# A change to a kernel

A Trainium2 kernel in raw Bass. Each change is traced through the code before it is run; then its result is given, and at the end why.

## The inputs

From the reference program:

~~~python
D_MODEL = 2048
BATCH = 1
SEQ = 256
DEPTH = 1
D_FF = 5632
CONV_WIDTH = 1024
CONV_K = 3
N_HEADS = 16
N_KV = 4
GROUP = N_HEADS // N_KV
HEAD_DIM = 64
ATTN_WIDTH = N_HEADS * HEAD_DIM
MIX_WIDTH = CONV_WIDTH + ATTN_WIDTH
KV_WIDTH = N_KV * HEAD_DIM
CMP_BLOCK = 32
CMP_STRIDE = 16
CMP_HIDDEN = 256
SLC_BLOCK = 64
SLC_TOPK = 16
N_LOCAL = 2
WINDOW = 512
Q_BLOCK = 128
N_GATES = 3
ROPE_THETA = 10000.0
EPS = 1e-6
NEG = -1e30
FORCE = 1e9
IN_WIDTH = 3 * CONV_WIDTH + ATTN_WIDTH + 6 * KV_WIDTH + N_GATES * N_HEADS
kernel_name = "hybrid_conv_nsa_macaron"
_drawn_inputs = setup_inputs
def setup_inputs(seed: int = 0) -> dict:
    key = jax.random.key(seed)
    ks = jax.random.split(key, 24)
    f32 = jnp.float32
    nrm = lambda k, shape, scale: (jax.random.normal(k, shape, f32) * scale)
    gain = lambda k, n: 1.0 + 0.02 * jax.random.normal(k, (DEPTH, n), f32)
    L = DEPTH
    return {
        "x": jax.random.normal(ks[0], (BATCH, SEQ, D_MODEL), f32),
        "ffn1_norm": gain(ks[1], D_MODEL),
        "ffn1_wg": nrm(ks[2], (L, D_MODEL, D_FF), D_MODEL ** -0.5),
        "ffn1_wu": nrm(ks[3], (L, D_MODEL, D_FF), D_MODEL ** -0.5),
        "ffn1_wd": nrm(ks[4], (L, D_FF, D_MODEL), D_FF ** -0.5),
        "mix_norm": gain(ks[5], D_MODEL),
        "w_in": nrm(ks[6], (L, D_MODEL, IN_WIDTH), D_MODEL ** -0.5),
        "conv_w": nrm(ks[7], (L, CONV_K, CONV_WIDTH), CONV_K ** -0.5),
        "cmp_k_w1": nrm(ks[8], (L, CMP_BLOCK, HEAD_DIM, CMP_HIDDEN), (CMP_BLOCK * HEAD_DIM) ** -0.5),
        "cmp_k_w2": nrm(ks[9], (L, CMP_HIDDEN, HEAD_DIM), CMP_HIDDEN ** -0.5),
        "cmp_k_pe": nrm(ks[10], (L, CMP_BLOCK, HEAD_DIM), 0.1),
        "cmp_v_w1": nrm(ks[11], (L, CMP_BLOCK, HEAD_DIM, CMP_HIDDEN), (CMP_BLOCK * HEAD_DIM) ** -0.5),
        "cmp_v_w2": nrm(ks[12], (L, CMP_HIDDEN, HEAD_DIM), CMP_HIDDEN ** -0.5),
        "cmp_v_pe": nrm(ks[13], (L, CMP_BLOCK, HEAD_DIM), 0.1),
        "conv_out_norm": gain(ks[14], CONV_WIDTH),
        "attn_out_norm": gain(ks[15], ATTN_WIDTH),
        "w_out": nrm(ks[16], (L, MIX_WIDTH, D_MODEL), MIX_WIDTH ** -0.5),
        "ffn2_norm": gain(ks[17], D_MODEL),
        "ffn2_wg": nrm(ks[18], (L, D_MODEL, D_FF), D_MODEL ** -0.5),
        "ffn2_wu": nrm(ks[19], (L, D_MODEL, D_FF), D_MODEL ** -0.5),
        "ffn2_wd": nrm(ks[20], (L, D_FF, D_MODEL), D_FF ** -0.5),
        "final_norm": 1.0 + 0.02 * jax.random.normal(ks[21], (D_MODEL,), f32),
    }
def setup_inputs(seed=0):
    import zlib
    import numpy as np
    out = dict(_drawn_inputs(seed))
    spreads = {}
    factors = {'ffn1_norm': 5.03,
     'cmp_k_pe': 5.458,
     'conv_out_norm': 5.827,
     'attn_out_norm': 5.85,
     'ffn2_norm': 8.0,
     'final_norm': 2.747}
    for name, (base, spread) in spreads.items():
        noise = np.random.default_rng([zlib.crc32(name.encode()), seed]).standard_normal(out[name].shape)
        drawn = base * np.exp(spread * noise) if base else spread * noise
        out[name] = __import__('jax').numpy.asarray(drawn.astype(out[name].dtype))
    for name, factor in factors.items():
        out[name] = (out[name] * factor).astype(out[name].dtype)
    return out
~~~

## The kernel

This version passes the check below. Parts that the changes do not touch are left out, as marked.

~~~python
import concourse.bass as bass
from concourse import mybir
from contextlib import ExitStack
F32 = mybir.dt.float32
F32R = mybir.dt.float32r
BF16 = mybir.dt.bfloat16
ALU = mybir.AluOpType
ACT = mybir.ActivationFunctionType
AX = mybir.AxisListType
P = 128
TOK = 256
NT = TOK // P
DM = 2048
FF = 5632
CH = 512
KD = DM // P
KF = FF // P
NFC = FF // CH
NDC = DM // CH
# ... lines 20 to 36 left out
PARTN = [6, 5]
# ... lines 38 to 146 left out
RS_FFN1, RS_MIX, RS_CONV, RS_ATT, RS_FFN2, RS_FINAL = range(6)
# ... lines 148 to 184 left out
def count(c, i=None, per=0):
    return c if i is None else i * per + c
def build_program(nc, a, out):
    USE, EXTRA, seen = mixer_banks()
    X_USE = {4: (0, NDC, seen[4]), 5: (0, NDC, seen[5])}
    def operand_use(which, b, n):
        return X_USE[4 + b][which] + n
    rows = lambda w: w.rearrange("(k p) n -> p k n", p=P)
    wg = [rows(a["ffn1_wg"][0]), rows(a["ffn2_wg"][0])]
    wu = [rows(a["ffn1_wu"][0]), rows(a["ffn2_wu"][0])]
    wd = [rows(a["ffn1_wd"][0]), rows(a["ffn2_wd"][0])]
    w_in = rows(a["w_in"][0])
    w_out = rows(a["w_out"][0])
    w1 = [a[f"cmp_{n}_w1"][0].rearrange("(k l) d f -> (l d) k f", l=2) for n in "kv"]
    w2 = [a[f"cmp_{n}_w2"][0].rearrange("(k p) d -> p k d", p=P) for n in "kv"]
    x_in = a["x"][0].rearrange("(t p) d -> p t d", p=P)
    y_out = out[0].rearrange("(t p) d -> p t d", p=P)
    x_parked = nc.dram_tensor("x_parked", (NT, P, DM), F32, kind="Internal").ap().rearrange("t p d -> p t d")
    at = [(nc.sbuf_base + 63) // 64 * 64]
    limit = nc.sbuf_usable_end
    def sb(name, shape, dt=F32):
        size = 2 if dt == BF16 else 4
        for n in shape[1:]:
            size *= n
        t = nc.alloc_sbuf_tensor_at(name, shape, dt, offset=at[0])
        at[0] += (size + 31) // 32 * 32
        assert at[0] <= limit, (name, at[0], limit)
        return t
    consts = sb("consts", [P, NCONST])
    vec_rows = sb("vec_rows", [P, P])
    vecs = sb("vecs", [P, NVEC])
    ident_b = sb("ident_b", [P, P], BF16)
    causal_b = sb("causal_b", [P, 2, P], BF16)
    cmask_b = sb("cmask_b", [P, NT, HEADS, NCP], BF16)
    w2k = sb("w2k", [P, 2, 2, HD])
    w2v = sb("w2v", [P, 2, HD])
    ssq = sb("ssq", [P, 6, NT, NDC])
    var = sb("var", [P, 6, NT])
    rs = sb("rs", [P, 6, NT])
    junk = sb("junk", [P, CH], BF16)
    x_at = at[0]
    x = sb("x", [P, NT, DM])
    raw = sb("raw", [P, SLOTS, GK, CH])
    w_hi = sb("w_hi", [P, SLOTS, GK, CH], F32R)
    w_lo = sb("w_lo", [P, SLOTS, GK, CH], F32R)
    h_at = at[0]
    hT_hi = sb("hT_hi", [P, KD, TOK], F32R)
    hT_lo = sb("hT_lo", [P, KD, TOK], F32R)
    zone = at[0]
    at[0] = h_at
    g_fin = sb("g_fin", [P, DM])
    at[0] = h_at + 4 * KD * TOK
    y_fin = sb("y_fin", [P, NT, DM])
    at[0] = zone
    guT_hi = sb("guT_hi", [P, 4 * PARTN[0], TOK], F32R)
    guT_lo = sb("guT_lo", [P, 4 * PARTN[0], TOK], F32R)
    wt_hi = sb("wt_hi", [P, 4, CH], F32R)
    wt_at = at[0]
    wt_lo = sb("wt_lo", [P, 4, CH], F32R)
# ... lines 244 to 249 stand in the diff
    gu = sb("gu", [P, NT, CH])
    sq_at = at[0]
    gu_sq = sb("gu_sq", [P, NT, CH])
    gu_raw = sb("gu_raw", [P, NT, QB, CH // QB])
    at[0] = wt_at
    wt = sb("wt", [P, 4, CH])
    at[0] = gs_at
    gs = sb("gs", [P, QUADS[0], 4, P])
    at[0] = hs_at
    hs = sb("hs", [P, 3, 4, P])
# ... lines 260 to 266 stand in the diff
    kv_at = at[0]
    p_kv = sb("p_kv", [P, NT, 2, KV, 2, HD])
    p_h = sb("p_h", [P, NT, CONV])
    p_b = sb("p_b", [P, NT, CONV])
    u_at = at[0]
    uT = sb("uT", [P, CT, TOK + 2])
    blk_at = at[0]
    pT_hi = sb("pT_hi", [P, GRP, CH], F32R)
    pT_lo = sb("pT_lo", [P, GRP, CH], F32R)
    k_at = at[0]
    k_hi = sb("k_hi", [P, KV, 2, TOK], F32R)
    k_lo = sb("k_lo", [P, KV, 2, TOK], F32R)
    prob_at = at[0]
    prob = sb("prob", [P, 2, GRP, CH])
    scr = sb("scr", [P, CONV])
    hid = scr[:, :].rearrange("p (a n) -> p a n", a=2)
    shifted = sb("shifted", [P, 2, P])
    pc = sb("pc", [P, NT, HEADS, NCP])
    den = sb("den", [P, NT, HEADS, 3])
    mins = sb("mins", [P, 2 * HEADS, 2])
    sums = sb("sums", [P, 2 * HEADS, 2])
    gate = sb("gate", [P, NT, HEADS, 3])
    cmin = sb("cmin", [P, NT, HEADS])
    csum = sb("csum", [P, NT, HEADS])
    top = at[0]
    yT = p_q[:, :, :].rearrange("p t (k m) -> p (t k) m", m=TOK)
    blk_f = p_b[:, :, :].rearrange("p t (k m) -> p (t k) m", m=P)
    kvd = p_h[:, :, :].rearrange("p t (v j d) -> p t v j d", v=2, j=KV)
    kT2 = uT[:, :, 0:TOK].rearrange("p (v j) t -> p v j t", v=2)
    at[0] = x_at
    q_st = sb("q_st", [P, HEADS // 2, 2, TOK], F32R)
    at[0] = kv_at
    v_st = sb("v_st", [P, NT, 2, KV, 2, HD], F32R)
    at[0] = blk_at
    p_kvc = sb("p_kvc", [P, NT, CH])
    at[0] = blk_at
    blk_st = sb("blk_st", [P, KD, 2, 2, KV * NCP], F32R)
    at[0] = blk_at
    aT_hi = sb("aT_hi", [P, CT, TOK], F32R)
    aT_lo = sb("aT_lo", [P, CT, TOK], F32R)
    at[0] = k_at
    ycT_hi = sb("ycT_hi", [P, CT, TOK], F32R)
    ycT_lo = sb("ycT_lo", [P, CT, TOK], F32R)
    at[0] = prob_at
    w_gate = sb("w_gate", [P, KD, NG])
    wg_st = sb("wg_st", [P, KD, 2, NG], F32R)
    gT = sb("gT", [P, TOK])
    at[0] = prob_at
    k_rot = sb("k_rot", [P, NT, 2, KV * HD])
    at[0] = prob_at + 8 * CONV
    qT = sb("qT", [P, 8, TOK])
    at[0] = prob_at
    att_sq = sb("att_sq", [P, CT, TOK])
    at[0] = u_at
    hidkT = sb("hidkT", [P, 2, KV * NCP])
    hidvT = sb("hidvT", [P, 2, KV, GRP, NCP])
    kcT = sb("kcT", [P, 2, 2, NCP])
    vcb = sb("vcb", [P, 2, GRP, HD])
    pcT = sb("pcT", [P, NT, 2, P])
    assert at[0] <= blk_at
    at[0] = top
# ... lines 328 to 336 left out
    with ctx:
# ... lines 338 to 371 left out
        gu_moved = sem("gu_moved")
# ... lines 373 to 379 left out
        hs_full = sem("hs_full")
# ... lines 381 to 605 left out
        def _(pe):
# ... lines 607 to 662 left out
            def job(c, n, hi, lo, pair, i=None, per=0, after={}, before={}, ends=True, start=0):
                for j in range(start, n):
# ... lines 665 to 667 left out
                    for f in after.get(j, ()):
# ... lines 669 to 714 left out
            def x_operand(which, j):
                pe.wait_ge(free[4 + j % 2], operand_use(which, j % 2, j // 2) + 1)
# ... lines 717 to 724 left out
            def ffn(f):
# ... lines 726 to 734 left out
                for p, (kind, q) in enumerate(FIRST):
                    if kind in (GATE, UP) and q not in ready:
                        x_operand(which, q)
# ... lines 738 to 782 left out
                def down(part):
# ... lines 784 to 787 left out
                    late = [g for g, (_, _, _, q) in enumerate(order) if q >= 2 * PARTN[part] - 2][0]
                    pe.wait_ge(silu_done, 2 * chunks_done)
                    pe.wait_ge(gu_lo, chunks_done - 1)
                    for g, (h, p, kind, q) in enumerate(order):
                        if g == late:
# ... lines 793 to 999 left out
            def mixer():
                after = {}
                def put(c, *fs):
                    after.setdefault(c, []).extend(fs)
# ... lines 1004 to 1029 left out
                for (job, j), c in AT.items():
                    n = job[-1]
                    if job[0] == "in":
# ... lines 1033 to 1038 left out
                        if n == 0:
                            x_operand(1, j)
# ... lines 1041 to 1062 left out
                    for f in after.get(c, ()):
# ... lines 1064 to 1071 left out
        def _(act):
# ... lines 1073 to 1080 left out
            def vectors():
# ... lines 1082 to 1096 left out
            def job(c, n, i=None, per=0, after={}, start=0):
                for j in range(start, n):
                    hi(c + j, i, per)
                    for f in after.get(j, ()):
# ... lines 1101 to 1109 left out
            def x_operand(which, n, b=None):
                vec0 = (V_FFN1, V_MIX, V_FFN2)[which]
                for b in range(2) if b is None else (b,):
                    scaled_operand(hT_hi, 4 * n + 2 * b, vec0, [(4 + b, operand_use(which, b, n))])
# ... lines 1114 to 1122 left out
            def root(phase):
                act.wait_ge(var_done, phase + 1)
                act.activation(var[:, phase, :], var[:, phase, :], ACT.Sqrt).then_inc(root_done, 1)
# ... lines 1126 to 1130 left out
                s = c % SLOTS
                act.wait_ge(landed[s], landed_value(c, i, CHUNK_SLOTS))
                act.wait_ge(group_done, count(c - SLOTS + 1, i, CHUNK_SLOTS))
                act.activation(w_hi[:, s, 1, :], raw[:, s, 1, :], ACT.Copy).then_inc(hi_ready, 1)
            def slot(f, c, kind, i=None):
                if kind == PAIR2:
                    hi_pair2(c, i)
                    wt_high(f, c - 1, 1, i)
                else:
                    hi(c, i, CHUNK_SLOTS)
                    if kind == PAIR:
                        wt_high(f, c, 0, i)
            def product1_copy(f, key, last, i=None):
                job = job_no(f, key)
                act.wait_ge(pair_done, count(pair_no(f, last) + 1, i, PAIRS))
                if job:
                    act.wait_ge(prod_used, count(job, i, 1))
                act.activation(z[:, 0, :], ps[:, PROD1, :], ACT.Copy).then_inc(prod1_copied, 1)
            def hs_high(f, late):
                sl = slice(0, 1) if late else slice(1, 3)
                act.wait_ge(hs_ready, 2 * f + late + 1)
                act.activation(hs_hi[:, sl, :, :], hs[:, sl, :, :], ACT.Copy).then_inc(hs_hi_ready, 1)
            def silu(f, n, i=None, tiles=range(NT)):
                if n == 0:
                    act.wait_ge(rs_done, (RS_FFN2 if f else RS_FFN1) + 1)
                else:
                    act.wait_ge(gu_squares, count(NFC * f + n, i, 1))
                for t in tiles:
                    act.wait_ge(gate_added, count(2 * (NFC * f + n) + t + 1, i, 2))
                    act.activation(gu[:, t, :], ps[:, t, :], ACT.Silu,
                                   scale=rs[:, RS_FFN2 if f else RS_FFN1, t:t + 1]).then_inc(silu_done, 1)
            def late_silu(f, n, t):
                if t == 0:
                    product1_copy(f, n, FFN0[f] + chunk_slot(n) + chunk_pairs(n)[-1])
                silu(f, n, tiles=(t,))
            def gu_operand(f, n, i=None):
                act.wait_ge(gu_moved, count(16 * QB * QB * (NFC * f + n + 1), i, 16 * QB * QB))
                part = int(n >= PART0[1])
                k = 4 * (n - PART0[part])
                dst = guT_hi[:, k:k + 4, :] if i is None else guT_hi[:, bass.ds(i * 4 + k, 4), :]
                act.activation(dst.rearrange("p k (g s) -> p k g s", s=SQ),
                               gu_raw[:, :, :, :].rearrange("p t a (k s) -> p k (t a) s", s=SQ),
                               ACT.Copy).then_inc(gu_hi, 1)
            def gs_high(n, quad, i=None):
                q = n - PART0[int(n >= PART0[1])]
                if quad is not None:
                    act.wait_ge(gs_ready, count(quad + 1, i, 1))
                    dst, src = [buf[:, q, :, :] if i is None else buf[:, bass.ds(i + q, 1), :, :].rearrange(
                        "p q s t -> p (q s) t") for buf in (gs_hi, gs)]
                    act.activation(dst, src, ACT.Copy).then_inc(gs_hi_ready, 1)
            def ffn(f):
                c = FFN0[f]
                phase = RS_FFN2 if f else RS_FFN1
                if f == 0:
                    def x_ready(n):
                        act.wait_ge(x_landed[n], 16)
                        if n == 0:
                            act.wait_ge(x_half_landed, 16)
                            act.wait_ge(warm_done, 2)
                    sq = [lambda n=n: square(RS_FFN1, n, lambda: x_ready(n)) for n in range(NDC)]
# ... lines 1191 to 1201 stand in the diff
                    for g in after.get(p, ()):
                        g()
                def chunk(n, i=None):
                    c = FFN0[f] + chunk_slot(n)
                    gu_at = 9 if n in THREE else 12
                    for p, (kind, _) in enumerate(chunk_table(n)):
# ... lines 1208 to 1213 stand in the diff
                            if p == gu_at:
                                gu_operand(f, n - 1, i)
                            if p == gu_at + 1:
                                gs_high(n - 1, quad_no(f, n - 1), i)
                        if n == PART0[1] and p == 0:
                            product1_copy(f, ("down", 0, 1), c - HALF[0] + last_pair(0, 1))
                        if p == 14 and n not in LATE:
                            product1_copy(f, n, c + chunk_pairs(n)[-1], i)
                        if p == 15 and n not in LATE:
                            silu(f, n, i, tiles=(0,))
                def down(part):
                    c = FFN0[f] + down_slot(part)
                    n_last = PART0[part] + PARTN[part] - 1
                    copies = {h * HALF[part] + left_end(part, h) + 2: h for h in range(NDC // 2)}
                    for g, (h, p, kind, _) in enumerate(down_job(part)):
                        slot(f, c + g, kind)
                        if n_last in LATE and g < NT:
                            late_silu(f, n_last, g)
                        if g == (12 if part == 0 else 10):
                            gu_operand(f, n_last)
                        if g in copies:
                            h1 = copies[g]
                            product1_copy(f, ("down", part, h1), c + h1 * HALF[part] + last_pair(part, h1))
                        if part == 1:
                            for n, g1 in enumerate((23, 25, 39)):
                                if g == g1 and (f or n < 2):
                                    x_square(RS_FINAL if f else RS_MIX, n, resid(R_FFN2B if f else R_FFN1B, n))
                            if f == 0 and g == X0_AT + 4:
                                x_operand(1, 0)
                for n in range(1, PARTN[0]):
                    chunk(n)
                down(0)
                for n in range(PART0[1], NFC):
                    chunk(n)
                down(1)
            def projected(jb):
                act.wait_ge(group_done, done("in", jb))
                if jb == 0:
                    act.wait_ge(rs_done, RS_MIX + 1)
                if jb == CB_UP:
                    act.wait_ge(blk_lo_ready, 2)
                if jb == CC_LO:
                    act.wait_ge(u_ready, 2)
                for t in range(NT):
                    src = ps[:, 2 * (jb % 2) + t, :]
                    if jb in (Q0, Q1):
                        dst = p_q[:, t, (jb - Q0) * CH:(jb - Q0) * CH + CH].rearrange("p (r two d) -> p two r d",
                                                                                       r=GRP, two=2)
                        src = src.rearrange("p (two r d) -> p two r d", r=GRP, two=2)
                    elif jb in (KS, KW):
                        dst = p_kv[:, t, jb - KS, :, :, :].rearrange("p j s d -> p s j d")
                        src = src.rearrange("p (s j d) -> p s j d", s=2, j=KV)
                    else:
                        buf, half = {KC: (p_kvc, 0), CC_UP: (p_cc, 0), CH_UP: (p_h, 1), CB_UP: (p_b, 1),
                                     CC_LO: (p_cc, 0), CB_LO: (p_b, 0)}[jb]
                        dst = buf[:, t, half * CH:half * CH + CH]
                    act.activation(dst, src, ACT.Copy, scale=rs[:, RS_MIX, t:t + 1]).then_inc(proj_done, 1)
            def q_operand(n):
                bank, u = USE["q", n]
                act.wait_ge(full[bank], u + 1)
# ... lines 1274 to 1413 left out
            def mixer():
                after = {}
                def put(c, *fs):
                    after.setdefault(c, []).extend(fs)
                put(MIX0, lambda: x_square(RS_MIX, NDC - 2, resid(R_FFN1B, NDC - 2)))
                put(MIX0 + 2, lambda: x_operand(1, 1))
                put(MIX0 + 4, lambda: x_operand(1, 2))
                put(MIX0 + 2, lambda: x_square(RS_MIX, NDC - 1, resid(R_FFN1B, NDC - 1)))
                put(MIX0 + 4, gate_w_load)
                put(MIX0 + 6, lambda: root(RS_MIX))
                put(MIX0 + 6, lambda: x_operand(1, NDC - 1))
# ... lines 1425 to 1468 left out
                put(o + 8, lambda: root(RS_CONV))
                put(o + 13, lambda: root(RS_ATT))
# ... lines 1471 to 1473 left out
                for n in range(NDC - 1):
                    put(AT[("out", NDC + n + 1), 3], lambda n=n: x_operand(2, n))
                    put(AT[("out", NDC + n + 1), 3] + 1, lambda n=n: x_square(RS_FFN2, n, resid(R_ATT, n)))
                return after
# ... lines 1478 to 1493 left out
            for t in range(NT):
                act.wait_ge(resid_done, resid(R_FFN2B, NDC - 1) - NT + t + 1)
                act.activation(junk[:, :], x[:, t, DM - CH:DM], ACT.Square,
# ... lines 1497 to 1500 left out
                act.activation(v, v, ACT.Sqrt, scale=1.0 / DM,
# ... lines 1502 to 1510 left out
        def _(dve):
# ... lines 1512 to 1532 left out
            def job(c, n, i=None, per=0, after={}, start=0):
                for j in range(start, n):
                    lo(c + j, i, per)
                    for f in after.get(j, ()):
                        f()
            OP_X = {0: 0, 1: 2 * NDC, 2: 2 * (2 * NDC)}
            def scaled_operand(hi_t, lo_t, tile0, vec0, banks, op0):
                for b, bank in enumerate(banks):
                    dve.wait_ge(operand_hi, op0 + b + 1)
                    for kk in range(2):
                        k = tile0 + 2 * b + kk
                        ins = stt(out=lo_t[:, k, :], in0=ps[:, bank, kk * TOK:kk * TOK + TOK],
                                  scalar=vecs[:, vec0 + k:vec0 + k + 1], in1=hi_t[:, k, :].bitcast(F32),
                                  op0=ALU.mult, op1=ALU.subtract)
                    ins.then_inc(free[bank], 1)
            def x_operand(which, n, b=None):
                vec0 = (V_FFN1, V_MIX, V_FFN2)[which]
                for b in range(2) if b is None else (b,):
                    scaled_operand(hT_hi, hT_lo, 4 * n + 2 * b, vec0, (4 + b,), OP_X[which] + 2 * n + b)
            def variance(phase, width, ssq_count, cols=NDC):
                dve.wait_ge(ssq_done, ssq_count)
                if cols > 1:
                    seq(nc.vector.tensor_reduce(var[:, phase, :], ssq[:, phase, :, 0:cols], axis=AX.X, op=ALU.add))
                    src = var[:, phase, :]
                else:
                    src = ssq[:, phase, :, 0]
                nc.vector.tensor_scalar(var[:, phase, :], src, 1.0 / width, EPS, ALU.mult,
                                        ALU.add).then_inc(var_done, 1)
            def inverse_root(phase):
                dve.wait_ge(root_done, phase + 1)
                nc.vector.reciprocal(rs[:, phase, :], var[:, phase, :]).then_inc(rs_done, 1)
                dve.wait_ge(rs_done, phase + 1)
            def weight_sums(f, c, i=None):
                s, no = c % SLOTS, pair_no(f, c)
                for u in range(2):
                    dve.wait_ge(landed[s + u], landed_value(c + u, i, CHUNK_SLOTS))
                if no:
                    dve.wait_ge(pair_done, count(no, i, PAIRS))
                w = raw[:, s:s + 2, :, :].rearrange("p u k n -> p (u k) n")
                tt(wt[:, T1:T3 + 1, :], w[:, 2, :].unsqueeze(1).to_broadcast([P, 2, CH]), w[:, 0::3, :],
                   ALU.subtract).then_inc(t1_ready, 1)
                dve.wait_ge(t1_ready, count(no + 1, i, PAIRS))
                tt(wt[:, T2, :], w[:, 3, :], wt[:, T1, :], ALU.subtract).then_inc(t2_ready, 1)
                dve.wait_ge(t2_ready, count(no + 1, i, PAIRS))
                tt(wt[:, T4, :], w[:, 1, :], wt[:, T2, :], ALU.subtract).then_inc(t_ready, 1)
            def wt_low(f, c, half, i=None):
                dve.wait_ge(t_hi_ready, count(2 * pair_no(f, c) + half + 1, i, 2 * PAIRS))
                sl = slice(2 * half, 2 * half + 2)
                tt(wt_lo[:, sl, :], wt[:, sl, :], wt_hi[:, sl, :].bitcast(F32),
                   ALU.subtract).then_inc(t_lo_ready, 1)
            def slot(f, c, kind, i=None):
                if kind == PAIR2:
                    s = c % SLOTS
                    dve.wait_ge(hi_ready, count(c + 1, i, CHUNK_SLOTS))
                    tt(w_lo[:, s, 1, :], raw[:, s, 1, :], w_hi[:, s, 1, :].bitcast(F32),
                       ALU.subtract).then_inc(lo_ready, 1)
                    wt_low(f, c - 1, 1, i)
                else:
                    lo(c, i, CHUNK_SLOTS)
                    if kind == PAIR:
                        weight_sums(f, c, i)
                        wt_low(f, c, 0, i)
# ... lines 1595 to 1601 stand in the diff
                    for b in range(2):
                        dve.wait_ge(free[4 + b], operand_use(2 if f else 0, b, 1) + 1)
                    pick = lambda buf: buf[:, k0:k0 + 2 * quads, :].rearrange("p (q r) t -> p q r t", q=quads)
                    tt(h, pick(hT_hi).bitcast(F32), pick(hT_lo).bitcast(F32), ALU.add).then_inc(hs_full, 1)
                    dve.wait_ge(hs_full, no)
                    tt(o(1), block_(1, 0), block_(1, 1), ALU.add).then_inc(hs1_ready, 1)
                    tt(o(3), block_(1, 0), block_(0, 0), ALU.subtract)
                else:
                    dve.wait_ge(hs1_ready, no)
                    tt(o(2), o(1), block_(0, 0), ALU.subtract).then_inc(hs2_ready, 1)
                    dve.wait_ge(hs2_ready, no)
                    tt(o(4), block_(0, 1), o(2), ALU.subtract).then_inc(hs_ready, 1)
            def hs_low(f, late):
                sl = slice(0, 1) if late else slice(1, 3)
                dve.wait_ge(hs_hi_ready, 2 * f + late + 1)
                tt(hs_lo[:, sl, :, :], hs[:, sl, :, :], hs_hi[:, sl, :, :].bitcast(F32),
                   ALU.subtract).then_inc(hs_lo_ready, 1)
            def product_sums(f, key, i=None):
                no = count(job_no(f, key) + 1, i, 1)
                tt(z[:, 0, :], ps[:, PROD6, :], z[:, 0, :], ALU.add).then_inc(prod_d, 1)
                dve.wait_ge(prod_d, no)
                tt(z[:, 1, :], ps[:, PROD7, :], z[:, 0, :], ALU.add).then_inc(prod_e, 1)
                dve.wait_ge(prod_e, no)
            def right_sums(f, key, i=None):
                no = count(job_no(f, key) + 1, i, 1)
                tt(z[:, 0, :], ps[:, PROD5, :], z[:, 0, :], ALU.add).then_inc(prod_f, 1)
                dve.wait_ge(prod_f, no)
                tt(z[:, 1, :], ps[:, PROD7, :], z[:, 0, :], ALU.add).then_inc(prod_free, 1)
            def gate_products(f, n, i=None):
                dve.wait_ge(prod1_copied, count(job_no(f, n) + 1, i, 1))
                tt(ps[:, 0, :], ps[:, 0, :], z[:, 0, :], ALU.add).then_inc(gate_added, 1)
                product_sums(f, n, i)
                tt(ps[:, 1, :], ps[:, 1, :], z[:, 1, :], ALU.add).then_inc(gate_added, 1)
            def up_products(f, n, i=None):
                dve.wait_ge(group_done, count(FFN0[f] + chunk_slot(n) + CHUNK_SLOTS, i, CHUNK_SLOTS))
                dve.wait_ge(prod_free, count(job_no(f, n) + 1, i, 1))
                tt(ps[:, 2:4, :], ps[:, 2:4, :], z[:, :, :], ALU.add).then_inc(prod_used, 1)
                dve.wait_ge(prod_used, count(job_no(f, n) + 1, i, 1))
            def left_residual(f, part, h, step):
                key = ("down", part, h)
                job = job_no(f, key)
                n, done = 2 * h, 2 * (2 * (2 * f + part) + h)
                cols = slice(n * CH, n * CH + CH)
                def add(t):
                    stt(out=x[:, t, cols], in0=z[:, t, :], scalar=0.5, in1=x[:, t, cols], op0=ALU.mult,
                        op1=ALU.add).then_inc(left_added, 1)
                    dve.wait_ge(left_added, done + t + 1)
                if step == 0:
                    dve.wait_ge(group_done, FFN0[f] + down_slot(part, h) + left_end(part, h))
                    dve.wait_ge(prod1_copied, job + 1)
                    for t in range(NT):
                        stt(out=x[:, t, cols], in0=ps[:, t, :], scalar=0.5, in1=x[:, t, cols], op0=ALU.mult,
                            op1=ALU.add).then_inc(left_read, 1)
                elif step == 1:
                    dve.wait_ge(left_read, done + 2)
                    add(0)
                    tt(z[:, 0, :], ps[:, PROD6, :], z[:, 0, :], ALU.add).then_inc(prod_d, 1)
                elif step == 2:
                    dve.wait_ge(prod_d, job + 1)
# ... lines 1661 to 1681 left out
                dve.wait_ge(right_read, NT * (2 * f + h + 1))
            def up(f, n, i=None):
                dve.wait_ge(silu_done, count(2 * (NFC * f + n + 1), i, 2))
                for t in range(NT):
                    stt(out=gu[:, t, :], in0=ps[:, 2 + t, :], scalar=rs[:, RS_FFN2 if f else RS_FFN1, t:t + 1],
                        in1=gu[:, t, :], op0=ALU.mult, op1=ALU.mult).then_inc(gu_done, 1)
            def gs_parts(n, i):
                q = n - PART0[int(n >= PART0[1])]
                return [b[:, q, :, :] if i is None else b[:, bass.ds(i + q, 1), :, :].rearrange(
                    "p q s t -> p (q s) t") for b in (gs_lo, gs, gs_hi)]
            def gu_sums(f, n, quad, i=None):
                if quad is not None:
                    dve.wait_ge(gu_moved, count(16 * QB * QB * (NFC * f + n + 1), i, 16 * QB * QB))
                    _, buf, _ = gs_parts(n, i)
                    o = lambda m: buf[:, m - 1, :].rearrange("p (a s) -> p a s", s=SQ)
                    src = lambda t, kk: gu_raw[:, t, :, (2 + kk) * SQ:(3 + kk) * SQ]
                    tt(o(1), src(1, 0), src(1, 1), ALU.add).then_inc(gs1_ready, 1)
                    tt(o(3), src(1, 0), src(0, 0), ALU.subtract)
                    dve.wait_ge(gs1_ready, count(quad + 1, i, 1))
                    tt(o(2), o(1), src(0, 0), ALU.subtract).then_inc(gs2_ready, 1)
                    dve.wait_ge(gs2_ready, count(quad + 1, i, 1))
                    tt(o(4), src(0, 1), o(2), ALU.subtract).then_inc(gs_ready, 1)
            def gu_operand(f, n, quad, i=None):
                dve.wait_ge(gu_hi, count(NFC * f + n + 1, i, 1))
                k = 4 * (n - PART0[int(n >= PART0[1])])
                sl = slice(k, k + 4) if i is None else bass.ds(i * 4 + k, 4)
                split = lambda u: u.rearrange("p k (g s) -> p k g s", s=SQ)
                ins = tt(split(guT_lo[:, sl, :]), gu_raw[:, :, :, :].rearrange("p t a (k s) -> p k (t a) s", s=SQ),
                         split(guT_hi[:, sl, :].bitcast(F32)), ALU.subtract)
                if quad is None:
                    ins.then_inc(gu_lo, 1)
            def gs_low(n, quad, i=None):
                if quad is not None:
                    dve.wait_ge(gs_hi_ready, count(quad + 1, i, 1))
                    low, buf, high = gs_parts(n, i)
                    tt(low, buf, high.bitcast(F32), ALU.subtract).then_inc(gu_lo, 1)
            def gu_transpose(f, n, i=None):
                dve.wait_ge(gu_done, count(2 * (NFC * f + n + 1), i, 2))
                for t in range(NT):
                    ins = nc.vector.transpose(gu_sq[:, t, :].rearrange("p (c k s) -> p c k s", c=QB, s=SQ),
                                              gu[:, t, :].rearrange("p (k c s) -> p c k s", c=QB, s=SQ))
                ins.then_inc(gu_squares, 1)
            def residual(n, done, pair, scale):
                dve.wait_ge(group_done, done)
                for t in range(NT):
                    xs = x[:, t, n * CH:n * CH + CH]
                    stt(out=xs, in0=ps[:, 2 * pair + t, :], scalar=scale(t), in1=xs,
                        op0=ALU.mult, op1=ALU.add).then_inc(resid_done, 1)
            half = lambda t: 0.5
            def final_gains(n):
                dve.wait_ge(g_fin_landed, 16)
                dve.wait_ge(resid_done, resid(R_FFN2B, n))
                for t in range(NT):
                    cols = slice(n * CH, n * CH + CH)
                    tt(y_fin[:, t, cols], x[:, t, cols], g_fin[:, cols], ALU.mult).then_inc(xg_ready, 1)
            def ffn(f):
                c = FFN0[f]
                if f == 0:
                    first_operands()
# ... lines 1741 to 1754 stand in the diff
                    slot(f, c + p, kind)
                    for g in after.get(p, ()):
                        g()
                def chunk(n, i=None):
                    c = FFN0[f] + chunk_slot(n)
                    gu_at = 9 if n in THREE else 12
                    for p, (kind, _) in enumerate(chunk_table(n)):
                        slot(f, c + p, kind, i)
                        if n == PART0[1]:
                            if p in TURN_STEPS:
                                left_residual(f, 0, 1, TURN_STEPS.index(p))
# ... lines 1766 to 1772 stand in the diff
                            if n - 1 in LATE and p == 1:
                                right_sums(f, n - 1)
                            if p == 2:
                                up_products(f, n - 1, i)
                                up(f, n - 1, i)
                            if p == 3:
                                gu_transpose(f, n - 1, i)
                            if p == gu_at:
                                gu_sums(f, n - 1, quad_no(f, n - 1), i)
                            if p == gu_at + 1:
                                gu_operand(f, n - 1, quad_no(f, n - 1), i)
                            if p == (14 if n in THREE else gu_at + 1):
                                gs_low(n - 1, quad_no(f, n - 1), i)
                        if p == 14 and n not in LATE:
                            gate_products(f, n, i)
                        if p == 15 and n not in LATE:
                            right_sums(f, n, i)
                def down(part):
                    c = FFN0[f] + down_slot(part)
                    n_last = PART0[part] + PARTN[part] - 1
                    order = down_job(part)
                    steps_at = left_steps(part)
                    for g, (h, p, kind, _) in enumerate(order):
                        slot(f, c + g, kind)
                        if n_last in LATE and g == 0:
                            gate_products(f, n_last)
                        if n_last in LATE and g == 1:
                            right_sums(f, n_last)
                        if g == 2:
                            up_products(f, n_last)
                            up(f, n_last)
                        if g == 3:
                            gu_transpose(f, n_last)
                        if g == (12 if part == 0 else 10):
                            gu_operand(f, n_last, None)
                        if g in steps_at:
                            for step in steps_at[g]:
                                left_residual(f, part, *step)
                        if part == 0 and g == HALF[0] + 4:
                            right_residual(f, 0)
                        if part == 1:
                            if g == HALF[1] + 2:
                                residual(1, FFN0[f] + down_slot(1, 1), 1, half)
                            if f == 0 and g == X0_AT + 4:
                                x_operand(1, 0)
                            if f == 1 and g in (23, 25, 39):
                                final_gains((23, 25, 39).index(g))
                for n in range(1, PARTN[0]):
                    chunk(n)
                down(0)
                for n in range(PART0[1], NFC):
                    chunk(n)
                down(1)
            def rope(x_lo, x_hi, x_all, s_lo, s_hi, s_all, cos, sin, shape_half, shape_all, last_out=None,
                     last_in=None):
                seq(tt(s_lo, x_hi, sin[0].to_broadcast(shape_half), ALU.mult))
                seq(tt(s_hi, x_lo, sin[1].to_broadcast(shape_half), ALU.mult))
                seq(tt(x_all, x_all, cos.to_broadcast(shape_all), ALU.mult))
                if last_out is None:
# ... lines 1832 to 2084 left out
            def mixer():
                after = {}
                def put(c, *fs):
                    after.setdefault(c, []).extend(fs)
                put(MIX0 + 2, lambda: x_operand(1, 1))
                put(MIX0 + 4, lambda: x_operand(1, 2))
                put(MIX0 + 1, lambda: residual(NDC - 1, MIX0, 1, half))
                put(MIX0 + 4, lambda: variance(RS_MIX, DM, 2 * NDC))
                put(MIX0 + 6, lambda: x_operand(1, NDC - 1))
                put(MIX0 + 7, lambda: inverse_root(RS_MIX))
# ... lines 2095 to 2138 left out
                put(o + 8, conv_variance, lambda: inverse_root(RS_CONV))
# ... lines 2140 to 2144 left out
                put(o + 13, att_variance, lambda: inverse_root(RS_ATT))
# ... lines 2146 to 2153 left out
                for n in range(NDC - 1):
                    put(AT[("out", NDC + n + 1), 3], lambda n=n: x_operand(2, n))
                return after
# ... lines 2157 to 2170 left out
            nc.vector.tensor_scalar(v, v, 1.0 / DM, EPS, ALU.mult, ALU.add).then_inc(final_var, 1)
            for t in range(NT):
# ... lines 2173 to 2176 left out
                xs = x[:, t, DM - CH:DM]
# ... lines 2178 to 2180 left out
                tt(y_fin[:, t, DM - CH:DM], xs, g_fin[:, DM - CH:DM], ALU.mult).then_inc(xg_ready, 1)
# ... lines 2182 to 2213 left out
def kernel(**inputs):
# ... lines 2215 to 2224 left out
    out = nc.dram_tensor("out_0_dram", (1, TOK, DM), _mybir.dt.from_np(_np.dtype("float32")),
# ... lines 2226 to 2229 left out
~~~

## The check

Each version is built for the chip and then run in the instruction-level simulator with its race detector on. The run must end, and the outputs must be finite and agree with the reference within bounds. A version can fail by a data race, a semaphore race, a deadlock, NaN or inf, wrong values, a read of memory that it has not written, or a refusal by the build. The simulator fills memory that was never written with NaN and refuses most reads of bytes that still belong to an earlier tile. The race detector takes semaphore waits and drains, with what follows from them, as order. Queue order serves between TensorE's matmuls and transposes, except in the row-tile case below; on another engine it does not order a compute instruction's write after an earlier compute instruction's read, whatever the distance. It also counts as data races, when nothing orders them, two engines on one PSUM bank and 32-partition quadrant, reads included; two matmuls from different row tiles of one tiling mode into one bank and quadrant; and two Pool instructions in which different Q7 cores both read or both write the same 16 partitions, the cores being counted from each operand's start partition. A wait on an engine's compute instruction covers its earlier compute instructions. Most reads of SBUF or PSUM bytes last written under another tensor's name are refused, padding included.

## Change 1, to the kernel above

~~~diff
--- before.py
+++ after.py
@@ -244,6 +244,7 @@
     gs_hi = sb("gs_hi", [P, QUADS[0], 4, P], F32R)
     gs_at = at[0]
     gs_lo = sb("gs_lo", [P, QUADS[0], 4, P], F32R)
+    late_at = at[0]
     hs_hi = sb("hs_hi", [P, 3, 4, P], F32R)
     hs_at = at[0]
     hs_lo = sb("hs_lo", [P, 3, 4, P], F32R)
@@ -260,7 +261,9 @@
     at[0] = sq_at
     z = sb("z", [P, 2, CH])
     at[0] = sq_at
-    h_sum = sb("h_sum", [P, 3, CH])
+    h_sum = sb("h_sum", [P, 2, CH])
+    at[0] = late_at
+    h_late = sb("h_late", [P, 1, CH])
     at[0] = zone
     p_cc = sb("p_cc", [P, NT, CH])
     p_q = sb("p_q", [P, NT, CONV])
@@ -1191,11 +1194,11 @@
                     op = [lambda n=n: x_operand(0, n) for n in range(NDC)]
                     first_operands()
                     x_operand(0, 0, 1)
-                    after = {1: [sq[0]], 2: [op[1]], 3: [sq[1]], 4: [op[2]],
-                             5: [lambda: hs_high(0, 0), sq[2]], 6: [op[3], sq[3]], 7: [lambda: root(RS_FFN1)], 10: [vectors], 15: [lambda: hs_high(0, 1)]}
+                    after = {2: [op[1]], 4: [op[2]], 6: [lambda: hs_high(0, 0), op[3]], 7: [sq[0]],
+                             10: [vectors, sq[1]], 11: [sq[2]], 14: [sq[3]], 15: [lambda: root(RS_FFN1)]}
                 else:
                     after = {2: [lambda: x_square(RS_FFN2, NDC - 1, resid(R_ATT, NDC - 1))], 3: [lambda: hs_high(1, 0)],
-                             5: [lambda: x_operand(2, NDC - 1)], 6: [lambda: root(RS_FFN2)], 15: [lambda: hs_high(1, 1)]}
+                             5: [lambda: x_operand(2, NDC - 1)], 6: [lambda: root(RS_FFN2)]}
                 for p, (kind, _) in enumerate(FIRST):
                     if f or p:
                         slot(f, c + p, kind)
@@ -1208,6 +1211,8 @@
                         slot(f, c + p, kind, i)
                         if n - 1 in LATE and n != PART0[1] and p < NT:
                             late_silu(f, n - 1, p)
+                        if n == 1 and p == 8:
+                            hs_high(f, 1)
                         if n - 1 not in LATE and p == 0:
                             silu(f, n - 1, i, tiles=(1,))
                         if n != PART0[1]:
@@ -1595,7 +1600,7 @@
             def h_sums(f, late, step):
                 sl = slice(0, 1) if late else slice(1, 3)
                 no, k0, quads = 2 * f + late + 1, 2 if late else 4, 1 if late else 2
-                h = h_sum[:, sl, :].rearrange("p q (r t) -> p q r t", r=2)
+                h = (h_late if late else h_sum)[:, :, :].rearrange("p q (r t) -> p q r t", r=2)
                 block_ = lambda t, kk: h[:, :, kk, t * P:t * P + P]
                 o = lambda n: hs[:, sl, n - 1, :]
                 if step == 0:
@@ -1741,14 +1746,13 @@
                     x_operand(0, 0, 1)
                     op = [lambda n=n: x_operand(0, n) for n in range(NDC)]
                     after = {2: [op[1]], 3: [lambda: h_sums(0, 0, 0)], 4: [op[2]], 5: [lambda: h_sums(0, 0, 1)],
-                             6: [op[3], lambda: hs_low(0, 0), lambda: variance(RS_FFN1, DM, NDC)],
-                             7: [lambda: inverse_root(RS_FFN1)]}
+                             6: [lambda: hs_low(0, 0)], 7: [op[3]], 14: [lambda: variance(RS_FFN1, DM, NDC)],
+                             15: [lambda: inverse_root(RS_FFN1)]}
                 else:
                     after = {1: [lambda: residual(NDC - 1, FFN0[1], 1, att_scale)],
                              2: [lambda: h_sums(1, 0, 0), lambda: h_sums(1, 0, 1)], 3: [lambda: hs_low(1, 0)],
                              4: [lambda: variance(RS_FFN2, DM, 3 * NDC)],
                              5: [lambda: x_operand(2, NDC - 1)], 7: [lambda: inverse_root(RS_FFN2)]}
-                after[14] = [lambda: h_sums(f, 1, 0), lambda: h_sums(f, 1, 1)]
                 for p, (kind, _) in enumerate(FIRST):
                     if f == 0 and p == 0:
                         continue
@@ -1766,7 +1770,9 @@
                             if p == 3:
                                 right_residual(f, 1)
                         else:
-                            if n == 1 and p == 4:
+                            if n == 1 and p in (7, 8):
+                                h_sums(f, 1, p - 7)
+                            if n == 1 and p == 9:
                                 hs_low(f, 1)
                             if n - 1 in LATE and p == 0:
                                 gate_products(f, n - 1)
~~~

### Trace

1. The hunks in order.
- SBUF layout: `late_at` is taken just before `hs_hi`.
- `h_sum` shrinks from [P,3,CH] to [P,2,CH] at `sq_at`, and `h_late` [P,1,CH] is laid at `late_at`.
- ACT `ffn`, f=0: `sq[0..3]` move from slots 1,3,5,6 to 7,10,11,14. `hs_high(0,0)` moves 5→6, `root` 7→15, and `hs_high(0,1)` leaves slot 15. For f=1, `hs_high(1,1)` leaves slot 15.
- ACT `chunk`: `hs_high(f, 1)` at n=1, p=8.
- DVE `h_sums`: the buffer is `h_late` or all of `h_sum`.
- DVE `ffn`, f=0: `op[3]` moves 6→7, `variance` 6→14, `inverse_root` 7→15. The `after[14]` late sums go, for both f.
- DVE `chunk`: n=1 runs step 0 at p=7, step 1 at p=8, and `hs_low` at p=9 instead of 4.

2. Bytes. `hs_hi` is 3·4·128·4 = 6144 B and begins at `late_at`. `h_late` is 512·4 = 2048 B, exactly `hs_hi[:, 0, :, :]`. That is the slice the late copy writes (`sl = slice(0, 1)`). It does not reach `hs_hi[:, 1:3]`, which the early sums' operands occupy. `at[0] = zone` follows at once, so no later offset moves. `h_sum` is now 4096 B, the same bytes as `z` and `gu_sq`. Its old third row lay in `gu_raw`, and that overlap disappears.

3. Shapes. Late: `h_late[:, :, :]` rearranges to [P,1,2,256]. `pick` takes tiles 2:4 as [P,1,2,256]. Early: [P,2,2,256] against tiles 4:8 with quads=2. Both agree. All operands are fp32 in SBUF at partition 0 for DVE, so the operands are legal.

4. Does ACT overwrite `h_late` while DVE still reads it? Step 0 writes `h_late` with `then_inc(hs_full, 1)` and waits `hs_full >= no`, which is 2 for f=0 and 4 for f=1. Then o(1) and o(3) read it. Step 1 waits `hs1_ready`, runs o(2), waits `hs2_ready`, then runs o(4) with `then_inc(hs_ready, 1)`. o(4) is the last reader, and a wait on it covers the earlier DVE instructions. ACT runs `act.wait_ge(hs_ready, 2 * f + late + 1)`, i.e. 2 or 4, before writing `hs_hi[:, 0:1]`. This closes the overlap. `hs_low` then reads bytes last written as `hs_hi`, after `hs_hi_ready`.

5. Does the f=1 write of `h_late` meet TensorE reads of `hs_hi[:,0]` from f=0? Those reads belong to FFN 1. DVE has since waited `group_done` for down jobs, the mixer and `residual(NDC - 1, FFN0[1], 1, att_scale)`. MATMULs complete in program order, so these waits cover them. DVE's own wait on `hs_hi_ready` 2 covers the old ACT write. Mixer tensors overlaid on these bytes precede the same `group_done`.

6. Numbering. `hs_full`, `hs1_ready` and `hs2_ready` run 1 (early f=0), 2 (late f=0), 3, 4. The order early, late, early, late is kept, because chunk 1 comes after `FIRST` and before the next FFN. `hs_ready` and `hs_hi_ready` behave alike.

7. Do tiles 2 and 3 still hold FFN operands at chunk 1? `x_operand(which, 0)` with b=1 writes tiles 2,3. The next writer is `x_operand(1, 0)` in `down(1)`, or `g_fin`/`y_fin` work at the end of f=1. The step-0 wait on `free[4 + b]` at use 1 has long been met and covers use 0. The inputs hold.

8. The early sums now cover `z[:,0]` too. f=0: the next user is `product1_copy(0, 0, ...)` through `late_silu` in chunk 1. ACT passed `hs_ready >= 1` in `hs_high(0, 0)`, after all early reads of `h_sum`. f=1: earlier `z` readers in f=0 are DVE instructions with waits between, plus the `group_done` at slot 1. `z` is not read before the copy rewrites it. No read crosses a name.

9. Would late sums in chunk 1 have hit `z` or `gu_sq`? With the old buffer they would: `gu_transpose` writes `gu_sq` at p=3 and the DMA reads it. `h_late` lies elsewhere, so p=7 is clear of this.

10. ACT against DVE in chunk 1. ACT: hi(8), then wait `hs_ready`. DVE: slot 7, step 0, slot 8 (needs ACT's hi(8), already issued), step 1. ACT proceeds to slot 9 and DVE to `lo(9)`, then `hs_low`. If slot 8 is a `PAIR`, `wt_high` needs `t1_ready`, and DVE issues that inside its slot 8, before step 1. No cycle between the two.

11. TensorE and the ring. The late quad's first use must wait for `hs_lo_ready`, now given after slot 9 of chunk 1. ACT's hi(9) needs `group_done` of the slot SLOTS before it. A cycle needs a late pair in chunk 1 that begins before slot 10−SLOTS. `chunk_table`, `chunk_pairs` and `SLOTS` are left out, so this cannot be settled. Nothing printed shows such an early pair. The last products are gathered at p=14, which leaves room for a later one.

12. `FIRST`, f=0, squares. ACT sq[3] follows slot 14. DVE `variance` after its slot 14 waits `ssq_done >= 4`. ACT slot 15 may need DVE's slot 15 sums, which follow `variance`, and that needs only sq[3], already issued. ACT `root` after slot 15 waits `var_done` 1, and DVE `inverse_root` after slot 15 waits `root_done` 1. First uses of `rs`: `silu` waits `rs_done`, and `up` comes in chunk 1 at p=2, after DVE's own wait. The chain closes.

13. Squares read `x` before it changes? x is first changed in `down(0)` behind `group_done`, whose hi copies ACT issues after sq[3]. `x_ready` with `x_landed`, `x_half_landed` and `warm_done` still goes before each square. The ACT work now ahead of it includes `hi`, operand copies from PSUM, and `hs_high`, each with its own waits. What the warm-up touches is left out.

14. Operands in `FIRST`. DVE step 1 is at 5, ACT `hs_high(0, 0)` at 6, DVE `hs_low` at 6: each follows its producer. ACT issues op[3] at 6 behind `hs_high`, and DVE takes it at 7 after `lo(7)`, which needs only ACT's hi(7). That stalls if TensorE needs quads 6 or 7 before slot 8−SLOTS. The `FIRST` table is left out, and nothing printed suggests that.

15. Removed blocks. `after[14]` carried both late steps for f=0 and f=1. Both return in `chunk(1)`, called for both f by `for n in range(1, PARTN[0])`. ACT's two `hs_high(·,1)` return likewise. Increments remain one each.

16. Weighing. The riskiest new access is `h_late` on top of `hs_hi[:,0]`; it closes on `act.wait_ge(hs_ready, 2 * f + late + 1)`. The remaining risk is a ring deadlock if a late pair comes early in chunk 1, which no printed line shows. The forecast is that the version passes.

Verdict before the run: it passes the check (chance of passing: 82 in 100).

### Result

The version passed the check. It also gave the right result on a Trainium2 chip.

## Why change 1 passed

A near version failed with a data race:

~~~text
RaceCondition: Single-core race (core 0)
WRITE(h_sum_84) without proper synchronization with prior op READ(gu_sq_78) that updates gu_moved to 16, but this WRITE only waited on gu_moved >= 0. The prior op is SDMA packets on SWDGE queue 0 (qPoolDynamic) engines 0,1,2,3,4,5,6,7,8,9,10,11,12,13,14,15 (#11 on engine 0).
Prior Instruction I-1604 :  PL DMACopy out=[dt.float32@gu_raw_79_set:[[1024, 32], [512, 2], [1, 128]]] in=[dt.float32@gu_sq_78_set:[[1024, 32], [512, 2], [1, 128]]] queue=qPoolDynamic mode=Copy oob_is_err=True cce_op=AluOpType.bypass single_packet=False ant_dge_precooked=False  update:S[gu_moved]+=16
[cut]
~~~

From that version to this one:

~~~diff
--- before.py
+++ after.py
@@ -245,4 +245,5 @@
     gs_at = at[0]
     gs_lo = sb("gs_lo", [P, QUADS[0], 4, P], F32R)
+    late_at = at[0]
     hs_hi = sb("hs_hi", [P, 3, 4, P], F32R)
     hs_at = at[0]
@@ -261,5 +262,7 @@
     z = sb("z", [P, 2, CH])
     at[0] = sq_at
-    h_sum = sb("h_sum", [P, 3, CH])
+    h_sum = sb("h_sum", [P, 2, CH])
+    at[0] = late_at
+    h_late = sb("h_late", [P, 1, CH])
     at[0] = zone
     p_cc = sb("p_cc", [P, NT, CH])
@@ -1598,5 +1601,5 @@
                 sl = slice(0, 1) if late else slice(1, 3)
                 no, k0, quads = 2 * f + late + 1, 2 if late else 4, 1 if late else 2
-                h = h_sum[:, sl, :].rearrange("p q (r t) -> p q r t", r=2)
+                h = (h_late if late else h_sum)[:, :, :].rearrange("p q (r t) -> p q r t", r=2)
                 block_ = lambda t, kk: h[:, :, kk, t * P:t * P + P]
                 o = lambda n: hs[:, sl, n - 1, :]
~~~

The change moves FFN-late `h_sums(f, 1, 0)` out of `FIRST` into chunk 1 at `p == 7`. There `gu_transpose` has already written `gu_sq` at `p == 3`, and Pool DMAs copy it to `gu_raw`. DVE's first printed wait on `gu_moved` for that chunk is in `gu_sums` or, through `gu_hi`, in `gu_operand`, at `gu_at` (9 or 12) or later.

The near version still wrote the late sum into the first row of `h_sum`, which starts at `sq_at`, the address of `gu_sq`. The message names that pair: WRITE(h_sum_84) against the DMA's READ(gu_sq_78), with only `gu_moved >= 0` waited for. In the kernel before the change the sums ran in `after[14]` of `FIRST`, before that FFN's first `gu_transpose`.

Here `h_late` lies at `late_at`, 2048 B exactly under `hs_hi[:, 0, :, :]`. No DMA of `gu_sq` touches it. Its one new overlap closes on `act.wait_ge(hs_ready, 2 * f + late + 1)`: o(4) is the last reader and carries `hs_ready`, so ACT overwrites only afterwards. For f=1, `group_done` waits put TensorE's earlier reads of `hs_hi` first.

The deciding rule is the checker's, seen in the message: a DMA's read is not ordered before a later write by a compute engine until a wait or a drain, or what follows from them, shows it complete; here the missing wait is on its completion semaphore, `gu_moved`. The Trainium skill's DMA page likewise counts only the full increment as completion.

The trace in hindsight. The forecast was right. Step 9 decided it: it named `gu_sq`, the transpose at p=3 and the DMA that reads it, which is the near version's race. Step 4 closed the new overlap with `hs_hi` by the `hs_ready` wait. Steps 11, 13 and 14 left doubts on `chunk_table`, `SLOTS`, the warm-up and the `FIRST` table, all left out; the pass settles them for this version. Step 8 took the first later user of `z` to be `late_silu`, which rests on the left-out contents of `LATE`. Step 5 on the mixer's overlaid tensors also leans on left-out lines.

To carry over. When a computation is moved to a later step, check its scratch buffer's aliases against DMAs in flight at the new step, and look for the wait on their completion semaphore before the scratch is written.
